# A change to a kernel

A Trainium2 kernel in Tile. Each change is traced through the code before it is run; then its result is given, and at the end why.

## The inputs

From the reference program:

~~~python
D_MODEL = 1024
BATCH = 1
SEQ = 1024
DEPTH = 1
DEC_BATCH = 1
DEC_SEQ = 64
PAST_LEN = 256
CHUNK = 64
N_META = 16
D_MIX = D_MODEL
H_GDN = 4
GDN_DK = 128
GDN_DV = 128
CONV_W = 4
CONV_DIM = H_GDN * (2 * GDN_DK + GDN_DV)
H_MLA = 4
Q_LORA = 384
KV_LORA = 256
DN = 128
DR = 64
DV_MLA = 128
ROPE_BASE = 10000.0
SM_SCALE = (DN + DR) ** -0.5
QB = 128
D_FF = 2816
EPS = 1e-6
L2_EPS = 1e-6
PROJ_SIZES = (CONV_DIM, H_GDN * GDN_DV, H_GDN, H_GDN, Q_LORA, KV_LORA, DR)
N_PROJ = sum(PROJ_SIZES)
kernel_name = 'hymba_gdn_mla_macaron_stream_step'
_drawn_inputs = setup_inputs
def setup_inputs(seed: int = 0) -> dict:
    key = jax.random.key(seed)
    ks = iter(jax.random.split(key, 40))
    f32 = jnp.float32
    nrm = lambda shape, scale: jax.random.normal(next(ks), shape, f32) * scale
    gain = lambda shape: 1.0 + 0.05 * jax.random.normal(next(ks), shape, f32)
    a_log = jnp.log(jax.random.uniform(next(ks), (DEPTH, H_GDN), f32, 1.0, 16.0))
    dt = jnp.exp(jax.random.uniform(next(ks), (DEPTH, H_GDN), f32, np.log(1e-3), np.log(1e-1)))
    dt_bias = dt + jnp.log(-jnp.expm1(-dt))
    return {
        'x_prompt': nrm((BATCH, SEQ, D_MODEL), 1.0),
        'x_sample': nrm((DEC_BATCH, DEC_SEQ, D_MODEL), 1.0),
        'cache_mla_ckv': nrm((DEPTH, DEC_BATCH, N_META + PAST_LEN, KV_LORA), 1.0),
        'cache_mla_krope': nrm((DEPTH, DEC_BATCH, N_META + PAST_LEN, DR), 1.0),
        'state_gdn': nrm((DEPTH, DEC_BATCH, H_GDN, GDN_DK, GDN_DV), GDN_DK ** -0.5),
        'state_conv': nrm((DEPTH, DEC_BATCH, CONV_W - 1, CONV_DIM), 1.0),
        'meta': nrm((N_META, D_MODEL), 1.0),
        'ffn1_norm': gain((DEPTH, D_MODEL)),
        'ffn1_wg': nrm((DEPTH, D_MODEL, D_FF), D_MODEL ** -0.5),
        'ffn1_wu': nrm((DEPTH, D_MODEL, D_FF), D_MODEL ** -0.5),
        'ffn1_wd': nrm((DEPTH, D_FF, D_MODEL), D_FF ** -0.5),
        'mix_norm': gain((DEPTH, D_MODEL)),
        'w_in': nrm((DEPTH, D_MODEL, N_PROJ), D_MODEL ** -0.5),
        'conv_w': nrm((DEPTH, CONV_W, CONV_DIM), CONV_W ** -0.5),
        'a_log': a_log,
        'dt_bias': dt_bias,
        'gdn_norm': gain((DEPTH, GDN_DV)),
        'q_norm': gain((DEPTH, Q_LORA)),
        'kv_norm': gain((DEPTH, KV_LORA)),
        'w_uq': nrm((DEPTH, Q_LORA, H_MLA * (DN + DR)), Q_LORA ** -0.5),
        'w_ukv': nrm((DEPTH, KV_LORA, H_MLA * (DN + DV_MLA)), KV_LORA ** -0.5),
        'w_out': nrm((DEPTH, D_MIX, D_MODEL), D_MIX ** -0.5),
        'ffn2_norm': gain((DEPTH, D_MODEL)),
        'ffn2_wg': nrm((DEPTH, D_MODEL, D_FF), D_MODEL ** -0.5),
        'ffn2_wu': nrm((DEPTH, D_MODEL, D_FF), D_MODEL ** -0.5),
        'ffn2_wd': nrm((DEPTH, D_FF, D_MODEL), D_FF ** -0.5),
        'final_norm': gain((D_MODEL,)),
    }
def setup_inputs(seed=0):
    import zlib
    import numpy as np
    out = dict(_drawn_inputs(seed))
    spreads = {}
    factors = {'gdn_norm': 2.834, 'q_norm': 8.0, 'ffn2_norm': 3.066}
    for name, (base, spread) in spreads.items():
        noise = np.random.default_rng([zlib.crc32(name.encode()), seed]).standard_normal(out[name].shape)
        drawn = base * np.exp(spread * noise) if base else spread * noise
        out[name] = jnp.asarray(drawn.astype(out[name].dtype))
    for name, factor in factors.items():
        out[name] = (out[name] * factor).astype(out[name].dtype)
    return out
~~~

## The kernel

This version passes the check below. Parts that the changes do not touch are left out, as marked.

~~~python
from contextlib import ExitStack
import math
from collections import Counter
import numpy as np
import concourse.bass as bass
import concourse.tile as tile
from concourse import mybir
F32 = mybir.dt.float32
F32R = mybir.dt.float32r
I32 = mybir.dt.int32
AF = mybir.ActivationFunctionType
ALU = mybir.AluOpType
# ... lines 13 to 18 left out
NF = DFF // P
# ... lines 20 to 22 left out
T_ = NS + NM + NPR
NC = 272
EPS = 1e-6
NEG = -1e30
H = 4
DK = 128
SM = float((128 + 64) ** -0.5)
CH = [(0, 336), (336, 384), (720, 384)]
# ... lines 31 to 79 left out
def f32(ap):
    return ap.bitcast(F32)
# ... lines 82 to 88 left out
def rsqrt(s, wk, dst, src, n, w, scale, eps, pool=False):
    V, G = s.nc.vector, s.nc.gpsimd
# ... lines 91 to 106 left out
def norm_chunk(s, c, X, x, src, free, gain, wk, ready, have=lambda k: lambda: 0.0, mixed=True):
    nc, T = s.nc, s.tasks
    off, w = CH[c]
    V, G = nc.vector, nc.gpsimd
# ... lines 111 to 145 left out
    nc, T = s.nc, s.tasks
# ... lines 147 to 155 left out
def take_in(s, t, src, X, wk, hp, ss, fl, after=(), squares=(), before=()):
    nc, T = s.nc, s.tasks
# ... lines 158 to 161 left out
    pool, tags, size, bufs = (s.wdp, ("wdh", "wdl"), DM, 2) if t % 8 < 4 else (hp, ("hh", "hl"), T_, 3)
# ... lines 163 to 192 left out
def take_norm(s, c, ss, X, x, gain, wk, fl, ready):
    yield 0, fl.wait(*CT[c])
    yield from norm_chunk(s, c, X, x, ss, (), gain, wk, ready, lambda k: fl.wait(*[(t, k // 4) for t in CT[c]]), c > 0)
def final_turn(s, c, h, XG, fl, bs, after=()):
    nc, T = s.nc, s.tasks
# ... lines 198 to 206 left out
    nc, T = s.nc, s.tasks
# ... lines 208 to 225 left out
    pool, bufs, size, name = s.pools[tag]
    ys = [f32(pool.tile([P, size], F32R, tag=name + g, name="fy", bufs=bufs))[:, :DM] for g in "hl"]
    ys.append(s.wp.tile([P, DM], F32, tag="raw", name="fy", bufs=s.raw_bufs))
# ... lines 229 to 241 left out
    T.free(tag, of=ys[1])
# ... lines 243 to 245 left out
    for dst, src in parts:
# ... lines 247 to 253 left out
class Clock:
    def __init__(self, nc):
        self.nc = nc
        self.at = dict.fromkeys(("tensor", "vector", "scalar", "gpsimd", "sync"), 0.0)
        self.done = {}
        self.used = {}
        self.rings = {}
        self.free = {}
        self.last = 0.0
# ... lines 263 to 272 left out
    def lag(self, *tiles):
        return max(0.0, self.complete(*tiles) - self.at["tensor"])
    def complete(self, *tiles):
        return max(self.done[x.tensor.name][0] for x in tiles) + 0.2
    def when(self, have, key):
        def f():
            x = have.get(key)
            return None if x is None else self.complete(*(x if isinstance(x, tuple) else (x,)))
        return f
    def cost(self, eng, op, out, ins):
        n = max(math.prod(x.shape[1:]) for x in ins + [out])
        if eng == "tensor":
            n = math.prod(out.shape[1:])
            k = 2 if self.at["tensor"] < 6.8 else 1
# ... lines 287 to 290 left out
    def note(self, eng, op, args, kw):
        aps = [x for x in list(args) + list(kw.values()) if hasattr(x, "tensor")]
        outs = [aps[0]] + ([kw["accum_out"]] if "accum_out" in kw else [])
        ins = [x for x in aps[1:] if x is not kw.get("accum_out")]
        t = 0.0
        for x in ins:
            if x.tensor.name in self.done:
                end, by = self.done[x.tensor.name]
                t = max(t, end + (LATENCY[by].get(eng, 0.2) if by != "sync" else 0.1))
        for x in outs:
            if x.tensor.name in self.free:
                t = max(t, self.used.get(self.free.pop(x.tensor.name), 0.0) + 0.2)
        if op == "dma_start":
            t = max(t, self.at[eng])
            size = math.prod(aps[0].shape) * 4
            self.at[eng] = t + max(0.45, size / 359e3)
            end = t + 2.6 + size / 270e3
            by = "sync"
        else:
            t = max(t, self.at[eng])
# ... lines 311 to 315 left out
            end = self.at[eng] = t + self.cost(eng, op, aps[0], ins)
        for x in outs:
            self.done[x.tensor.name] = (end, by)
        for x in outs + ins:
            self.used[x.tensor.name] = max(end, self.used.get(x.tensor.name, 0.0))
        if eng != "sync" or "dram" not in str(aps[0].space).lower():
            self.last = max(self.last, end)
# ... lines 323 to 344 left out
class Tasks:
# ... lines 346 to 348 left out
        self.tasks = []
    def add(self, gen, rank):
        i = next((i for i, t in enumerate(self.tasks) if t[0] > rank), len(self.tasks))
        self.tasks.insert(i, [rank, gen, self.clock.at["tensor"], (), ()])
    def take(self, *names):
        for n in names:
            self.idle[n].pop(0)
    def free(self, *names, of=None):
        for n in names:
            self.idle[n].append(self.clock.used[of.tensor.name] + 0.2 if of is not None else self.clock.last)
            self.idle[n].sort()
# ... lines 360 to 372 left out
    def step(self):
        ck = self.clock
        now = ck.at["tensor"]
# ... lines 376 to 384 left out
        ck.at["tensor"] = max(ck.at["tensor"], t)
        ck.last = ck.at["tensor"]
# ... lines 387 to 393 left out
        x[2] = ck.at["tensor"] + w[0] if w else ck.last + 0.1
        x[3] = [y for y in r if isinstance(y, str)]
        x[4] = [y for y in r if callable(y)]
CAPS = {"sg": 4, "nt": 4, "hf": 2, "h": 3, "wd": 2, "wh": 1, "xr": 8, "ol": 2, "rawh": 1, "dg": 1, "b": 8, "raw": 2, "w": 3, "wz": 1, "wk": 2, "ext": 2, "cv": 2, "u0": 3, "u1": 3, "u2": 3, "zs": 4, "M": 4,
# ... lines 398 to 403 left out
    def __init__(self, tag, src, a, n, raw="raw"):
        self.tag, self.src, self.a, self.n, self.raw = tag, src, a, n, raw
# ... lines 406 to 409 left out
def weights(s, items):
    nc, T = s.nc, s.tasks
    raws = []
    for i, x in enumerate(items):
        while len(raws) < len(items) and (len(raws) < i + 2 or items[len(raws)].raw != "raw"):
            y = items[len(raws)]
            yield 0, y.raw
            T.take(y.raw)
            if y.raw == "raw":
                raws.append(s.wp.tile([P, 1024], F32, tag="raw", name="raw", bufs=s.raw_bufs)[:, :y.a * y.n])
            else:
                raws.append(f32(s.fh.tile([P, T_], F32R, tag="hh", name="raw", bufs=CAPS["h"]))[:, :y.a * y.n])
            d = raws[-1].rearrange("p (a n) -> p a n", n=y.n)
            for dst, ap in y.src if isinstance(y.src, list) else [(lambda d: d, y.src)]:
                nc.sync.dma_start(dst(d), ap)
        yield nc.lag(raws[i]), x.tag, lambda: 0.0 if x.tag in s.pools else None
# ... lines 426 to 431 left out
        nc.scalar.copy(h, raws[i])
        yield
        getattr(nc, x.lo).tensor_tensor(l, raws[i], f32(h), ALU.subtract)
# ... lines 435 to 439 left out
    def add(self, name, t=0.0):
        self[name] = t
# ... lines 442 to 451 left out
def ffn(s, X, xs, W, wk, hp, ready, order, after):
    nc, T = s.nc, s.tasks
    V, A = nc.vector, nc.scalar
    wg, wu, wd = W
# ... lines 456 to 466 left out
    def gated(j, c, b):
# ... lines 468 to 476 left out
        A.copy(h, f[:, :w])
        yield
        V.tensor_tensor(l, f[:, :w], f32(h), ALU.subtract)
        T.free("hf")
        fl.add((j, c), nc.complete(*hs[j]))
    def product(w, c, out, j, last):
# ... lines 483 to 488 left out
        if last:
            T.free("w")
        T.add(out(j, c, b), -1)
    def passes(bs, ws, movs, first, last):
        for i, (x, y) in enumerate(PASSES):
            for c in range(3):
                nc.tensor.matmul(bs[c][:, :CH[c][1]], ws[x], movs[c][y], start=(first and i == 0), stop=(last and i == 2))
# ... lines 496 to 505 left out
    def gu(j, skip=False):
        if not skip:
            yield from all_chunks(wg[j], silu, j)
# ... lines 509 to 511 left out
        yield from all_chunks(wu[j], gated, j)
# ... lines 513 to 529 left out
    for c in range(3):
        for i, (w, out, j) in enumerate(((wg[0], silu, 0), (wu[0], gated, 0), (wg[1], silu, 1))):
            T.add(product(w, c, out, j, c == 2), 50 + 3 * c + i)
    yield from gu(1, True)
    for j in range(2, NF, 2):
        yield from gu(j)
        yield from down(j - 2)
        if j < NF - 2:
            yield from gu(j + 1)
# ... lines 539 to 542 left out
    for c in order:
        o, w = CH[c]
        yield from product(wg[j + 1], c, silu, j + 1, c == order[-1])
        yield from product(wu[j + 1], c, gated, j + 1, c == order[-1])
# ... lines 547 to 557 left out
F = 276
NPL = 5
def pieces(c):
    return [(t, max(TT[t][0], F * c), min(sum(TT[t]), F * c + F)) for t in (2 * c, 2 * c + 1, 2 * c + 2)]
STEPS = (("P1", "A0", 0, "B"), ("P5", "S0", 3, "D"), ("P6", "S1", 4, "B"), ("P3", "T1", 2, "D"),
         ("P7", "T0", 5, "B"), ("P2", "A1", 1, "E"), ("P4", "B1", 6, "B"))
class Halves:
    def __init__(self, px, p):
        self.px, self.p = px, p
        self.h, self.l = {}, {}
    def new(self, k, dtype=F32):
        return self.px.tile([P, 4, F], dtype, tag=f"s{self.p}{k}", name=f"s{self.p}{k}")
    def high(self, nc, i, src, tile=None):
        self.h[i] = tile or self.new(i, F32R)
        nc.scalar.copy(self.h[i], src)
    def low(self, eng, i, src, tile=None):
        self.l[i] = tile or self.new(7 + i, F32R)
        eng.tensor_tensor(self.l[i], src, f32(self.h[i]), ALU.subtract)
def in_rows(s, t, src, xr, dst, ss, fl, rank, before=(), after=()):
    nc, T = s.nc, s.tasks
# ... lines 578 to 588 left out
    for h in range(2):
# ... lines 590 to 593 left out
        to = [(dst(c, h)[:, :, lo - F * c:hi - F * c], lo - o, hi - o) for c in range(4) for i, lo, hi in pieces(c) if i == t]
        T.add(in_out(s, to, b, h, lambda h=h: fl.add((t, h))), rank)
# ... lines 596 to 599 left out
def in_out(s, to, b, h, done):
    nc = s.nc
    for dst, lo, hi in to:
        (nc.scalar.copy if h else nc.vector.tensor_copy)(dst, b.rearrange("p (k t) -> p k t", k=4)[:, :, lo:hi])
    s.tasks.free("b")
    done()
    return
    yield
def norm_pair(s, p, ss, src, x, raw, more, gain, wk, waits, ready, spill, free):
    nc, T = s.nc, s.tasks
    V = nc.vector
    raws = None
# ... lines 612 to 614 left out
    for i in (0, 1):
# ... lines 616 to 625 left out
        for gi, (t, lo, hi) in enumerate(pieces(c)):
# ... lines 627 to 630 left out
        raws = raws or raw()
        for h in (0, 1):
            yield nc.lag(rb), waits(c, h)
            at, dst = src(c, h), raws[2 * i + h]
            for k in range(4):
                V.scalar_tensor_tensor(dst[:, k, :], rb[:, :F], gain[:, 4 * h + k:4 * h + k + 1], at[:, k, :], ALU.mult, ALU.mult)
# ... lines 637 to 639 left out
            if op < 7 or more:
                x.high(nc, op, dst, more and op == 7 and more(0))
                yield nc.lag(dst)
                low(op, dst, more and op == 7 and more(1))
        if not p:
            spill(c)
    B11, B21, B12, B22 = raws
    X3, X4 = x.new(4), x.new(5)
    V.tensor_tensor(X3, B12, B11, ALU.subtract)
    x.high(nc, 3, X3)
    yield nc.lag(X3)
    V.tensor_tensor(X4, B22, X3, ALU.subtract)
# ... lines 652 to 654 left out
    V.tensor_tensor(B12, B22, B12, ALU.subtract)
    V.tensor_tensor(B11, B21, X4, ALU.subtract)
# ... lines 657 to 664 left out
class Ring:
    def __init__(self, s, name, tiles):
        self.s, self.name, self.tiles, self.n = s, name, tiles, 0
        s.tasks.caps[name] = len(tiles)
        s.tasks.idle[name] = [0.0] * len(tiles)
    def take(self):
        self.s.tasks.take(self.name)
        self.n += 1
        return self.tiles[(self.n - 1) % len(self.tiles)]
    def more(self, tile):
        T = self.s.tasks
        self.tiles.append(tile)
        self.n = 1
        T.caps[self.name] += 1
        T.idle[self.name].append(T.clock.at["tensor"])
def half_loads(s, seq, wg, wu, rings, raw):
    nc = s.nc
    for e, (j, ps) in enumerate(seq):
        for n, w, k in (("rA", wg, 0), ("rL", wu, 0), ("rH", wu, 4)):
            yield 0, n
# ... lines 685 to 703 stand in the diff
        for i, n in enumerate("AB"):
            h, l = (rings["A"] if n == "A" else to).take()
            rs = [(raw[e, "rA"], slice(0, 1024))]
            if i:
                yield 0, nc.when(raw, (e, "rL")), nc.when(raw, (e, "rH"))
                rs = [(raw[e, "r" + x], slice(o, o + 512)) for x, o in (("L", 0), ("H", 512))]
            for x, o in rs:
                A.copy(h[:, o], x)
            yield nc.lag(h)
            for x, o in rs:
                V.tensor_tensor(l[:, o], x, f32(h[:, o]), ALU.subtract)
            W[e, n] = h, l
            T.free(*(("rL", "rH") if i else ("rA",)))
    for e in range(NPL, len(seq)):
        yield 0, "rT", nc.when(raw, (e, "rA")), nc.when(raw, (e, "rL"))
        a0, a1 = [raw[e, "rA"][:, o:o + 512] for o in (0, 512)]
        b0 = raw[e, "rL"]
        t0 = rings["rT"].take()
        V.tensor_tensor(t0, a0, b0, ALU.subtract)
        yield 0, "A"
        ah, al = rings["A"].take()
        A.copy(ah, raw[e, "rA"])
        yield nc.lag(ah), nc.when(raw, (e, "rH"))
        b1 = raw[e, "rH"]
        V.tensor_tensor(b0, b0, b1, ALU.add)
        V.tensor_tensor(al, raw[e, "rA"], f32(ah), ALU.subtract)
        for i in (0, 1):
            W[e, f"A{i}"] = ah[:, 512 * i:512 * i + 512], al[:, 512 * i:512 * i + 512]
# ... lines 732 to 741 stand in the diff
        yield 0, "B", nc.when(raw, (e, "rH"))
        h, l = rings["B"].take()
        nc.scalar.copy(h, raw[e, "rH"])
        yield nc.lag(h), nc.when(W, (e, "S0"))
        nc.vector.tensor_tensor(l, raw[e, "rH"], f32(h), ALU.subtract)
        W[e, "B1"] = h, l
        T.free("rH")
def plain_steps(s, js, W, x, ready, tmp, hd, done):
    nc, T = s.nc, s.tasks
    V, A = nc.vector, nc.scalar
    hbs = []
    def gated(e, c, bs):
        yield 0, "sg"
        T.take("sg")
        t = tmp.tile([P, 384], F32, tag="sg", name="sg", bufs=CAPS["sg"])[:, :F]
        A.activation(t, bs[0][:, :F], AF.Silu)
        T.free("b")
        yield nc.lag(t), lambda: nc.complete(bs[1]) if len(bs) > 1 else None
        if not c:
            T.take("hb")
# ... lines 762 to 764 left out
        if c:
            yield nc.lag(hbs[e])
            nc.sync.dma_start(hd[js[e]][:, :2 * F], hbs[e])
            T.free("hb", of=hbs[e])
            done.add((js[e], 0), nc.complete(hbs[e]) + 3.0)
    for c, e in [(0, 0), (0, 1), (1, 0), (1, 1)] + [(c, e) for e in range(2, NPL) for c in (0, 1)]:
        bs = []
        for n in "AB":
            yield 0, "b", nc.when(W, (e, n))
            b = grab(s)
            for k in range(8):
# ... lines 776 to 778 left out
                mm3(nc, b[:, :F], [w[:, k * P:k * P + P] for w in W[e, n]], (x.h[op][:, k % 4, :], x.l[op][:, k % 4, :]), k == 0, k == 7)
# ... lines 780 to 784 left out
def half_steps(s, seq, W, x, ready, tmp, hd, done, hooks):
    nc, T = s.nc, s.tasks
    V, A = nc.vector, nc.scalar
    last = {"S1": "S", "T0": "T", "A1": "A", "B1": "B"}
# ... lines 789 to 797 left out
    def first(b, t, hb, fl, p, j):
# ... lines 799 to 803 left out
        nc.sync.dma_start(hd[j][:, 2 * F * p:2 * F * p + 2 * F], hb)
        T.free("hb", of=hb)
        done.add((j, p), nc.complete(hb) + 3.0)
    for e, (j, ps) in list(enumerate(seq))[NPL:]:
        bs, sn, hbs, fl = {}, {}, {}, Flags()
        for name, op, i, bk in STEPS:
            for p in ps:
                new = name in ("P1", "P5", "P2")
                tag = {"P1": "sg", "P5": "nt", "P6": ("sg", "nt")[p]}.get(name)
                need = ["b"] * new + [tag] * (tag is not None) + ["hb"] * (name == "P7")
                yield (0, *need, ready.wait((p, i)), nc.when(W, (e, op)))
# ... lines 815 to 817 left out
                w, y = W[e, op], (x[p].h[i], x[p].l[i])
                for k in range(4):
                    for n, (u, v) in enumerate(PASSES):
                        nc.tensor.matmul(b[:, :F], w[u][:, k * P:k * P + P], y[v][:, k, :], start=(new and k + n == 0), stop=(k + n == 5), skip_group_check=not new)
                if tag:
                    T.take(tag)
                    t = sn[p, name] = tmp.tile([P, 384], F32, tag=tag, name="sn", bufs=CAPS[tag])[:, :F]
                    A.copy(t, b[:, :F])
# ... lines 826 to 840 left out
            if op in last:
                T.free(last[op] + "!" * (e == len(seq) - 1))
        if e in hooks:
            hooks[e]()
def down_loads(s, wd, slots, W, raws):
    nc, T = s.nc, s.tasks
    n = len(raws)
    def load(j):
        yield 0, "raw"
        T.take("raw")
        raws.append(s.wp.tile([P, 1024], F32, tag="raw", name="raw", bufs=s.raw_bufs))
        nc.sync.dma_start(raws[-1], wd[j * P:(j + 1) * P, :])
    for j in range(NF):
        if n <= j + 1 < NF:
            yield from load(j + 1)
        name, tiles = slots[j]
        yield nc.lag(raws[j]), name
        T.take(name)
        h, l = tiles()
        nc.scalar.copy(h, raws[j])
        yield nc.lag(h)
        nc.vector.tensor_tensor(l, raws[j], f32(h), ALU.subtract)
        W[j] = tuple(t.rearrange("p (k n) -> p k n", n=P) for t in (h, l))
        if j >= n:
            T.free("raw")
def inner_loads(s, hd, raw, slots, done, hs):
    nc, T = s.nc, s.tasks
    raws = []
    def load(g):
        yield 0, "ir", done.wait(*[(2 * g + i, p) for i in (0, 1) for p in (0, 1)])
        T.take("ir")
        raws.append(raw(g))
        for i in (0, 1):
            nc.sync.dma_start(raws[g][:, i, :], hd[2 * g + i])
    yield from load(0)
    for g in range(NF // 2):
        if g + 1 < NF // 2:
            yield from load(g + 1)
        name, tiles = slots(g)
        yield nc.lag(raws[g]), name
        T.take(name)
        h, l = tiles()
        for i in (0, 1):
            nc.scalar.copy(h[:, i, :], raws[g][:, i, :])
            yield nc.lag(h)
            nc.vector.tensor_tensor(l[:, i, :], raws[g][:, i, :], f32(h[:, i, :]), ALU.subtract)
# ... lines 887 to 889 left out
def down(s, R, x4, W, hs, free, last_group, after):
    nc, T = s.nc, s.tasks
    def evac(g, m, bs):
        X = x4[m] if g == 0 and m < len(x4) else R[:, m, :]
        for c, (o, w) in enumerate(CH):
# ... lines 895 to 899 left out
    def ready(j):
        return nc.when(W, j), nc.when(hs, j)
    for g in range(0, NF - 2, 2):
        for m in range(8):
            yield (0, "b", "b", "b", *ready(g), *ready(g + 1))
            bs = [grab(s) for c in range(3)]
            for i in (0, 1):
                for n, (x, y) in enumerate(PASSES):
                    for c, (o, w) in enumerate(CH):
                        nc.tensor.matmul(bs[c][:, :w], W[g + i][x][:, m, :], hs[g + i][y][:, o:o + w], start=(i + n == 0), stop=(i == 1 and n == 2))
# ... lines 910 to 915 left out
    for c, (o, w) in enumerate(CH):
        for m in range(8):
            yield (0, "b", *ready(g), *ready(g + 1))
            b = grab(s)
            for i in (0, 1):
                mm3(nc, b[:, :w], [t[:, m, :] for t in W[g + i]], [t[:, o:o + w] for t in hs[g + i]], i == 0, i == 1)
            T.add(after(c, m, b), -1)
def start(ctx, tc, cst, vecs, raw_bufs=2, w_bufs=3):
# ... lines 924 to 928 left out
    s.tasks = Tasks(nc, CAPS)
    s.pc = ctx.enter_context(tc.tile_pool(name="const", bufs=1))
    s.wp = ctx.enter_context(Pool(nc, tc.tile_pool(name="wp", bufs=1)))
    s.ps = ctx.enter_context(Pool(nc, tc.tile_pool(name="ps", bufs=8, space=PSUM)))
    s.dram = ctx.enter_context(tc.tile_pool(name="dram", bufs=1, space=DRAM))
# ... lines 934 to 937 left out
    s.at = {}
    r = 0
    for name, ap in vecs:
        s.at[name] = s.vec[:, r:r + ap.shape[0]]
        r += ap.shape[0]
    return s
def start2(s, cst, vecs, wk):
    nc, T = s.nc, s.tasks
# ... lines 946 to 948 left out
    at = 0
    for i, vs in enumerate((vecs[:1], vecs[1:])):
# ... lines 951 to 962 left out
        nc.vector.tensor_copy(s.vec[:, at:at + r], b[:, :r])
        T.free("b")
        at += r
def resid(s, c, m, b, X, accs, wk, then, scale):
    nc, T = s.nc, s.tasks
# ... lines 968 to 979 left out
    yield from square(s, c, m, X, accs, wk)
# ... lines 981 to 984 left out
    nc, T = s.nc, s.tasks
# ... lines 986 to 998 left out
    nc, T = s.nc, s.tasks
# ... lines 1000 to 1029 left out
    nc, T = s.nc, s.tasks
# ... lines 1031 to 1043 left out
def gate_tile(s, t, n, b, wk):
    nc, T = s.nc, s.tasks
# ... lines 1046 to 1050 left out
    nc.scalar.copy(q[:n], b[:n, 8:392])
# ... lines 1052 to 1066 left out
def rope(s, wk, dst, src, t, n, a):
# ... lines 1068 to 1071 left out
    lo, hi = dst[:, :, 0:32], dst[:, :, 32:64]
# ... lines 1073 to 1078 left out
    nc.vector.tensor_tensor(lo, lo, t1[:n], ALU.subtract)
    nc.vector.tensor_tensor(hi, hi, t2[:n], ALU.add)
def gates(s, wk, a_log, dt_bias):
    nc, T = s.nc, s.tasks
    gp = s.gp
    V, A = nc.vector, nc.scalar
    def tmp(n, shape=(P, 9, 4)):
        return wk.tile(list(shape), F32, name=n)
# ... lines 1087 to 1132 left out
    V.tensor_tensor(s.ed, s.gl, s.gc, ALU.subtract)
# ... lines 1134 to 1142 left out
    for i, a in enumerate((s.gc, s.beta, s.eg)):
# ... lines 1144 to 1159 left out
    nc, T = s.nc, s.tasks
# ... lines 1161 to 1186 left out
    nc, T = s.nc, s.tasks
    V = nc.vector
# ... lines 1189 to 1195 left out
        V.tensor_copy(e[:, 0:3], s.at["state"].rearrange("p (r j) -> p r j", r=3)[:, :, j])
# ... lines 1197 to 1247 left out
def gdn_group(s, h, c, got, M, state, wk, outs):
    nc, T = s.nc, s.tasks
    V, G, A = nc.vector, nc.gpsimd, nc.scalar
# ... lines 1251 to 1253 left out
    take, free = T.take, T.free
# ... lines 1255 to 1258 left out
        return wk.tile(list(shape), dt, tag=tag, name=f"{name}g{h}{c}", bufs=bufs)
# ... lines 1260 to 1380 left out
    def expand(name, src, tag):
        dst = hold(name, tag=tag)
# ... lines 1383 to 1387 left out
        X = tl("Xp", (P, 3, 32), bufs=2)
# ... lines 1389 to 1405 left out
    X = hold("X")
# ... lines 1407 to 1416 left out
    X = hold("X")
# ... lines 1418 to 1489 left out
    on = hold("on")
# ... lines 1491 to 1498 left out
    of = fl(tl("of", tag="on"))
# ... lines 1500 to 1506 left out
def store(s, dst, src, tag=None):
# ... lines 1508 to 1510 left out
        s.tasks.free(tag, of=src)
def pair(pool, name, shape, bufs=1):
    return tuple(pool.tile(list(shape), F32R, tag=f"{name}{i}", name=f"{name}{i}", bufs=bufs) for i in "hl")
def put(s, parts, done=None):
    nc = s.nc
    for dst, src, scale in parts:
# ... lines 1517 to 1521 left out
    for dst, src, scale in parts:
# ... lines 1523 to 1530 left out
    nc, T = s.nc, s.tasks
# ... lines 1532 to 1546 left out
    nc, T = s.nc, s.tasks
# ... lines 1548 to 1561 left out
    for r0, nr, seq, o0 in rows_out(t):
# ... lines 1563 to 1571 left out
    nc, T = s.nc, s.tasks
# ... lines 1573 to 1599 left out
    nc, T = s.nc, s.tasks
# ... lines 1601 to 1608 left out
def query_split(s, c, k, tk, tag, cqs, fl):
    nc, T = s.nc, s.tasks
# ... lines 1611 to 1617 left out
    nc.scalar.copy(hi, tk)
    yield nc.lag(hi)
    nc.gpsimd.tensor_tensor(lo, tk, f32(hi), ALU.subtract)
    T.free(tag, of=tk)
    s.loads_left -= 1
    fl.add((c, k), nc.complete(lo))
def query_rope(s, wk, t, b):
    nc, T = s.nc, s.tasks
# ... lines 1626 to 1639 left out
    nc.scalar.copy(s.qr[:, :, o:o + n], b4)
    yield
    lo = s.qr[64:P, :, o:o + n]
    nc.vector.tensor_tensor(lo, b4[64:P], f32(lo), ALU.subtract)
# ... lines 1644 to 1653 left out
def latent_in(s, wk, i, c_ckv, c_kr, fl):
    nc, T = s.nc, s.tasks
# ... lines 1656 to 1676 left out
    nc.scalar.copy(s.krT[0][:, o:o + n], kr)
    yield
    nc.vector.tensor_tensor(s.krT[1][:64, o:o + n], kr[:64], f32(s.krT[0][:64, o:o + n]), ALU.subtract)
    yield from put(s, [([x[:, :, o:o + n] for x in s.cT], b[:, 0:256].rearrange("p (k t) -> p k t", k=2)[:, :, :n], None)])
# ... lines 1681 to 1685 left out
def mla_values(s, ws, j, tiles, fl):
    nc, T = s.nc, s.tasks
    js = slice(256 * j, 256 * j + 256)
# ... lines 1689 to 1699 left out
def value_out(s, b, i, n, js, fl):
    nc = s.nc
    nc.scalar.copy(s.v[:n, i, js], b[:n, :256])
    s.tasks.free("b")
    if i == 0:
        yield
        nc.scalar.copy(s.vm[:16, js], s.v[64:80, 0, js])
# ... lines 1707 to 1711 left out
    nc, T = s.nc, s.tasks
# ... lines 1713 to 1725 left out
def mla_attend(s, wk, h, t, kv, fl):
    nc, T = s.nc, s.tasks
    V = nc.vector
    take, free = T.take, T.free
    o, n = TT[t]
    pieces = []
    def score(dst, ks):
        mm3(nc, dst, qx, [x[:, ks] for x in kn], True, False)
        nc.tensor.matmul(dst, s.qr[:, h, o:o + n], s.krT[0][:, ks], start=False, stop=False)
        nc.tensor.matmul(dst, s.qr[:, h, o:o + n], s.krT[1][:, ks], start=False, stop=True)
    if t == 0:
        L = NC + 80
        e = [0, L]
        keys = [(0, P, 9), (P, P, 10), (2 * P, 16, 11), (NC, 80, 0)]
    else:
        L = 16 + P * t
        nb = -(-L // 512)
        q = L // nb // 2 * 2
        e = [q * i for i in range(nb)] + [L]
# ... lines 1745 to 1749 left out
    wk = wk()
# ... lines 1751 to 1753 left out
    for i in range(nb):
        b = grab(s)
        m = e[i + 1] - e[i]
        last = i == nb - 1
        if t == 0:
            score(b[:n, 0:NC], slice(T_, TA))
            score(b[:n, NC:NC + 80], slice(0, 80))
        else:
            score(b[:n, :m], slice(64 + e[i], 64 + e[i + 1]))
# ... lines 1763 to 1765 left out
        if not last:
            yield 0
    yield
    if t == 0:
        V.memset(b[0:NS, NC + NS:L], NEG)
# ... lines 1771 to 1783 left out
    for i, (b, c0, m) in enumerate(pieces):
# ... lines 1785 to 1793 left out
    V.tensor_scalar(pp[:n, :L], pp[:n, :L], rs[:n], None, ALU.mult)
# ... lines 1795 to 1802 left out
    hv = slice(P * h, P * h + P)
    def turn(i0):
        b = grab(s)
        for j, (c0, m, _) in enumerate(keys[i0:i0 + 4]):
            nc.tensor.transpose(b[:m, j * P:j * P + n], pp[:n, c0:c0 + m], s.ident[:n, :n])
        return b
    def fetch(i0, b):
        ks = keys[i0:i0 + 4]
        copy = V.tensor_copy if (i0 // 4) % 2 else nc.scalar.copy
        j = 0
        if z and i0 == 0:
            copy(pm[:16, :n], b[:16, :n])
            j = 1
        while j < len(ks):
# ... lines 1817 to 1820 left out
            copy(PT[:m, i0 + j - z:i0 + j2 - z, :n], b[:m, j * P:j2 * P].rearrange("p (a b) -> p a b", b=P)[:, :, :n])
            j = j2
        free("b")
    def weigh(i0):
        for j, (c0, m, vi) in enumerate(keys[i0:i0 + 4]):
# ... lines 1826 to 1832 left out
    for i, i0 in enumerate(i0s):
# ... lines 1834 to 1841 left out
    of = s.w2.tile([P, 384], F32, tag="of", name="mof", bufs=2)[:, :P]
    take("of")
    nc.scalar.copy(of[:, :n], ob[:, :n])
# ... lines 1845 to 1857 left out
def gdn_tasks(s, got, state_gdn, wk, outs):
    for h in range(H):
# ... lines 1860 to 1863 left out
    nc, T = s.nc, s.tasks
# ... lines 1865 to 1870 left out
def out_split(s, c, k, o, tag, XH, XL, ready):
# ... lines 1872 to 1874 left out
    nc.scalar.copy(XH[:, k, :], o)
    yield nc.lag(XH)
    (nc.gpsimd if k % 2 else nc.vector).tensor_tensor(XL[:, k, :], o, f32(XH[:, k, :]), ALU.subtract)
    ready.add((c, k), nc.complete(XL))
    s.tasks.free(tag, of=o)
# ... lines 1880 to 1882 left out
def out_proj(s, cs, xs, ws, ready, evac, cond):
    nc, T = s.nc, s.tasks
    for m in range(8):
        yield (0, split_w(nc, ws[m]), cond) + ("b",) * len(cs)
        bs = [grab(s) for c in cs]
        for k in range(8):
# ... lines 1889 to 1892 left out
            for i, (x, y) in enumerate(PASSES):
                for b, c in zip(bs, cs):
                    nc.tensor.matmul(b[:, :CH[c][1]], ws[m].w[x][:, k, :], xs[c][y][:, k, :], start=(k == 0 and i == 0), stop=(k == 7 and i == 2))
        T.free("w")
        for b, c in zip(bs, cs):
            T.add(evac(c, m, b), -1)
ET = mybir.EngineType
def layer_kernel(tc, cst, x_prompt, x_sample, cache_mla_ckv, cache_mla_krope, state_gdn, state_conv, meta,
# ... lines 1901 to 1907 left out
    vecs = [
        ("f1", rows(ffn1_norm)), ("mix", rows(mix_norm)), ("f2", rows(ffn2_norm)), ("fin", rows(final_norm[None, :])), ("qn", rows(q_norm)),
        ("gdn", rows(gdn_norm)), ("conv", conv_w.rearrange("o i (j p) -> (o i j) p", p=P)), ("state", state_conv.rearrange("o b r (j p) -> (o b r j) p", p=P))]
# ... lines 1911 to 1918 left out
    with ExitStack() as ctx:
        ctx.enter_context(tc.manual_schedule(engines={ET.PE, ET.DVE, ET.Activation, ET.Pool, ET.SP}))
        s = start(ctx, tc, cst, vecs)
        nc, T = s.nc, s.tasks
# ... lines 1923 to 1934 left out
        x1 = [s.dram.tile([P, 8, w], F32, name=f"x1_{c}") for c, (_, w) in enumerate(CH)]
        s.oT = [s.dram.tile([P, 8, w], F32, name=f"oT_{c}") for c, (_, w) in enumerate(CH)]
        s.cq = [s.dram.tile([P, 3, w], F32, name=f"cq{c}") for c, (_, w) in enumerate(CH)]
# ... lines 1938 to 1944 left out
        wx, stg, wk = left("wx"), left("stg"), left("tmp")
        x01 = [Halves(right("xs0"), 0), Halves(left("xs1"), 1)]
        s.pools.update(w=(s.wp, 3, 1024, "w"))
        s.gates_left, s.rows, s.tails_done, s.latents_left, s.queries_left, s.loads_left, s.gdn_left = 18, None, 0, 9, 9, 9, 13
        s.turn = dict.fromkeys(range(H), 0)
        s.att_left = dict.fromkeys(range(H), 9)
        s.o_left = {(c, h): 3 for c in range(3) for h in range(H)}
        s.o_done, state = Flags(), Flags()
        s.mixing = state.wait("mixing")
        got = {h: {} for h in range(H)}
        s.waste = x01[0].new(13).rearrange("p k t -> p (k t)")[:, :DM]
        nc.scalar.activation(s.waste[:, 0:1], s.ones[:, 0:1], AF.Silu)
        n1, tin = Flags(), Flags()
# ... lines 1958 to 1961 left out
        hd = [s.dram.tile([P, T_], F32, name=f"hd{j}") for j in range(NF)]
        staged = {}
        def half_of(c, h):
            if c < 2:
                return stage[c][:, 4 * h:4 * h + 4, :]
            if (c, h) not in staged:
                staged[c, h] = x01[1].new({(2, 0): 9, (2, 1): 10, (3, 0): 12, (3, 1): 4}[c, h])
            return staged[c, h]
        xr = [0, 1, 2, 3, 5, 8, 11]
        for t in range(9):
            T.add(in_rows(s, t, x_rows(t), lambda t=t: x01[1].new(xr[t % 7]), half_of, ss, tin, -4 if t < 5 else 8,
                          (tin.wait(("xr", t - 7)),) if t > 6 else (), (n1.wait((0, 0)),) if t > 4 else ()), -3 if t < 3 else -1.5 if t < 5 else 10 + t)
# ... lines 1974 to 1979 left out
        def raw_of(p):
            if p:
                return [stage[c][:, 4 * h:4 * h + 4, :] for c in (0, 1) for h in (0, 1)]
            return x01[1].new(7), x01[0].new(11), x01[0].new(6), x01[0].new(12)
        for p in (0, 1):
            T.add(norm_pair(s, p, ss, half_of, x01[p], lambda p=p: raw_of(p), None if p else lambda i: x01[1].new((6, 13)[i], F32R), s.at["f1"], wk, there, n1, spill, state.wait("plain") if p else lambda: 0.0), 5 + p)
        T.add(warm_up(s, lambda: (0, 0) in n1), 1e9)
        T.add(start2(s, cst, vecs, wk), -4)
        seq = [(j, [0]) for j in range(NPL)] + [(j, [0, 1]) for j in range(NPL, NF)] + [(j, [1]) for j in range(NPL)]
        wps = [tuple(s.wp.tile([P, 1024], F32R, tag=t, name=t, bufs=3) for t in ("wh", "wl")) for i in range(3)]
        raws = [s.wp.tile([P, 1024], F32, tag="raw", name="raw", bufs=s.raw_bufs) for i in range(2)]
        wxs = [wx.tile([P, 1024], F32R if i < 3 else F32, tag=f"wx{i}", name=f"wx{i}") for i in range(4)]
        rings = {n: Ring(s, n, ts) for n, ts in (("A", [wps[2], wps[0]]), ("S", [wps[1]]), ("T", [(wxs[1], wxs[2])]), ("B", [(wxs[0][:, :512], wxs[0][:, 512:])]),
                                                 ("rA", [wxs[3]]), ("rL", [raws[1][:, :512]]), ("rH", [raws[1][:, 512:], raws[0][:, 512:]]), ("rT", [raws[0][:, :512]]))}
        raw, W1, Wd, hs, done = {}, {}, {}, {}, Flags()
        E = len(seq)
        assert E % 2
# ... lines 1997 to 1999 left out
            return lambda: tuple(wx.tile([P, 1024], F32R, tag=f"wx{k}", name=f"wx{k}") for k in ks)
        kinds = {"w": of_w, "x": of_x(1, 2), "y": of_x(0, 3)}
        slots = [("d" + x, kinds[x]) for x in "wwxwywxwywxwywxwywwwxy"]
        for j, n in enumerate(("A", "S!", "T!", "A!", "B!")):
            slots[j] = (n, slots[j][1])
        for n, k in (("A!", 0), ("S!", 0), ("T!", 0), ("B!", 0), ("dw", 0), ("dx", 0), ("dy", 0), ("ir", 2), ("is", 1), ("ix", 0)):
            T.idle[n] = [0.0] * k
            T.caps[n] = k
        xs = [None] * 3
        def big(px, n, w, dtype):
            return px.tile([P, 8, w], dtype, tag=n, name=n)
        def pairs(t):
            return t.rearrange("p k t -> p (k t)")[:, :2 * T_].rearrange("p (i t) -> p i t", i=2)
        def split_tiles(px, cs):
            for c in cs:
                xs[c] = tuple(big(px, f"X{x}{c}", CH[c][1], F32R) for x in "HL")
        state_px, x4, wd2 = {}, [], []
        def first_pair_done():
            right.close(1)
            px = state_px[0] = right("xpA")
# ... lines 2020 to 2028 stand in the diff
            T.add(inner_loads(s, hd, lambda g: pairs(big(px, ("XH1", "XL1")[g % 2], CH[1][1], F32)), inner_slots, done, hs), -2)
            for i in (0, 1):
                yield 0, lambda: 0.0 if (E - NPL + 1 + i, "B1") in W1 else None
# ... lines 2032 to 2039 stand in the diff
                    x4.append(t[:, i, :])
            T.add(down_loads(s, ffn1_wd[0], slots, Wd, wd2), -2)
        def inner_slots(g):
            if g % 2:
                return "ix", lambda: [pairs(big(state_px[0], f"X{x}0", CH[0][1], F32R)) for x in "HL"]
# ... lines 2045 to 2050 stand in the diff
            yield 0, lambda: 0.0 if (E - 1, "B1") in W1 else None
            T.free("raw", "raw")
        T.add(to_down(), -2)
        wv = w_in[0].rearrange("(k p) n -> p k n", p=P)
        wa = gate_weights(w_in[0])
        wh = [[Weight("wz" if kind == 3 else "w", wv[:, :, (4 * kind + h) * P:(4 * kind + h + 1) * P], 8, P) for kind in range(4)] for h in range(H)]
        wl = [Weight("w", wv[:, 3 * i:min(8, 3 * i + 3), 2440:2760], min(8, 3 * i + 3) - 3 * i, 320) for i in range(3)]
        wq = query_weights(w_uq[0])
        wkv = [key_weights(w_ukv[0], 0)] + value_weights(w_ukv[0]) + [key_weights(w_ukv[0], h) for h in range(1, H)]
        n2 = Flags()
        accs = {}
        def after1(c, m, b):
            accs.setdefault(c, [])
            def then():
                nc.sync.dma_start(x1[c], X[c])
                state.add(("x1", c))
                T.add(stats(s, c, accs[c], s.at["mix"], X[c], xs[c], wk, n2), -1)
            return resid(s, c, m, b, X[c], accs[c], wk, then, 0.5)
        X = []
        def last_group():
            split_tiles(state_px[0], (0, 1))
            T.free("w", "w", "w")
            T.add(weights(s, wa + sum(wh, []) + wl + wq), -2)
        def freed(g):
            return ["d" + "wwxwywxwywxwywxwywwwxy"[j] for j in (g, g + 1)] + ["ix" if g // 2 % 2 else "is"]
# ... lines 2076 to 2082 stand in the diff
            split_tiles(right("xp2"), (2,))
            pR = left("R")
            R = pR.tile([P, 8, T_], F32, name="R")
            s.pools["wh"] = (pR, 1, 784, "wh")
            X.extend(R[:, :, o:o + w] for o, w in CH)
            for m in range(4, 8):
                nc.sync.dma_start(R[:, m, :], x0[m])
            yield from down(s, R, x4, Wd, hs, freed, last_group, after1)
            yield from proj_gates(s, xs, wa, wk, n2)
            for h in range(H):
                yield from head_proj(s, xs, wh[h], h, got[h])
            yield 0, lambda: 0.0 if s.rows is not None else None
            lt = left("lt")
            T.add(conv_out(s, outs, s.gw), 20)
            cqs, fq = {}, Flags()
            T.add(query_in(s, cqs, fq), 50)
            yield from proj_latent(s, xs, wl, lt, kv_norm, outs)
            right.close(2)
            s.mq = right("mq")
            s.q3 = s.mq.tile([P, 3, T_], F32R, tag="q3", name="q3")
            p1, s.mw1 = right("mp1"), right("mw1")
            yield from mla_queries(s, p1, s.q3, s.mw1, wq, cqs, fq)
# ... lines 2105 to 2111 left out
            state.add("attend")
            fl.add("q")
            fl.add("mw3")
        def mix():
            yield 0, lambda: 0.0 if s.gates_left == 0 else None, state.wait(*[("x1", c) for c in range(3)]), n2.wait(*[(c, 7) for c in range(3)])
# ... lines 2117 to 2122 left out
            state.add("mixing")
            gdn_tasks(s, got, state_gdn[0, 0], s.gw, outs)
            with pool("gt") as gt:
                yield from gates(s, gt, a_log, dt_bias)
        fl, kv = Flags(), {}
        def latents():
# ... lines 2129 to 2136 left out
            yield from mla_latents(s, p2, s.w2, cache_mla_ckv[0, 0], cache_mla_krope[0, 0], fl)
# ... lines 2138 to 2141 left out
            for i in (3, 0, 1, 2):
                tiles = range(3 * i, 3 * i + 3)
                yield 0, fl.wait(*[("c", t) for t in tiles])
                yield from mla_keys(s, s.w2, wkv[0], 0, kv, (i,), fl)
                yield from mla_values(s, vw, 0, tiles, fl)
            T.free("wk", "wk")
            yield from mla_values(s, vw, 1, range(12), fl)
            T.free("wk")
            for h in range(1, H):
                yield from mla_keys(s, s.w2, wkv[2 + h], h, kv, range(4), fl)
                T.free("wk")
            state.add("keys")
# ... lines 2154 to 2156 left out
        for h in range(H):
# ... lines 2158 to 2163 left out
        def add_x1(c, m, b):
            nc.vector.tensor_tensor(s.X2[c][:, m, :], b[:, :CH[c][1]], s.X2[c][:, m, :], ALU.add)
            T.free("b")
            state.add(("o", c, m))
            return
            yield
        def after_o(c, m, b):
            acc2.setdefault(c, [])
            def then():
                T.add(stats(s, c, acc2[c], s.at["f2"], s.X2[c], s.xs2[c], s.fw2, n3), -1)
            return resid(s, c, m, b, s.X2[c], acc2[c], s.fw2, then, None)
        def squares0():
            yield 0, state.wait("out", *[("o", 0, m) for m in range(8)]), "sg", "sg"
            T.take("sg", "sg")
            a = [s.fw2.tile([P, 384], F32, tag="sg", name="acc", bufs=CAPS["sg"]) for i in (0, 1)] + [0]
            for m in range(8):
                yield from square(s, 0, m, s.X2[0], a, s.fw2)
            yield from stats(s, 0, a[:2], s.at["f2"], s.X2[0], s.xs2[0], s.fw2, n3)
        fin, XGs = Flags(), {}
        order2 = (1, 2, 0)
        def after2(c, m, b):
# ... lines 2185 to 2191 left out
            def then():
                last = c == order2[-1]
                T.add(final_chunk(s, c, sums[c], fin, bs[c], y_rows, s.fw2, "h" if c == order2[1] else "w", own), -1)
                if not last:
# ... lines 2196 to 2201 left out
            return resid_final(s, c, m, b, s.X2[c], XG, s.at["fin"], sums[c], fin, s.fw2, then, own)
        def flow2():
            yield 0, state.wait("keys", "attend"), s.o_done.wait((0, 0), (0, 1), (0, 2), (0, 3))
# ... lines 2205 to 2211 left out
            yield from out_proj(s, (0,), s.xs2, wo[0], oin, add_x1, lambda: nc.complete(s.X2[0]))
            yield 0, state.wait("out")
            yield from out_proj(s, (1, 2), s.xs2, wo[1], oin, after_o, lambda: 0.0)
            yield from ffn(s, s.X2, s.xs2, W2, s.fw2, s.fh2, n3, order2, after2)
        def after_attention():
# ... lines 2217 to 2224 left out
            for c in (1, 2):
                s.xs2.append(tuple(s.px2.tile([P, 8, CH[c][1]], F32R, name=f"X{x}{c}") for x in "HL"))
# ... lines 2227 to 2229 left out
            state.add("out")
            for c in (1, 2):
                yield from out_in(s, c, s.xs2[c], oin, s.fw2, "sg", 1.2)
# ... lines 2233 to 2239 left out
        while T.tasks:
            T.step()
# ... lines 2242 to 2248 left out
def kernel(**inputs):
    import concourse.bacc as _bacc
    from concourse.bass_utils import run_bass_kernel_spmd as _run
    nc = _bacc.Bacc("TRN2", target_bir_lowering=False, num_devices=1)
    arrays, args = {}, []
    for name, a in [("constants", constants())] + [(n, inputs[n]) for n in _INS]:
        a = np.ascontiguousarray(a)
        arrays[f"in_{name}_dram"] = a
        args.append(nc.dram_tensor(f"in_{name}_dram", a.shape, mybir.dt.from_np(a.dtype), kind="ExternalInput").ap())
    for i, shape in enumerate(_OUTS):
        args.append(nc.dram_tensor(f"out_{i}_dram", shape, F32, kind="ExternalOutput").ap())
# ... lines 2260 to 2263 left out
~~~

## The check

Each version is built for the chip and then run in the instruction-level simulator with its race detector on. The run must end, and the outputs must be finite and agree with the reference within bounds. A version can fail by a data race, a semaphore race, a deadlock, NaN or inf, wrong values, a read of memory that it has not written, or a refusal by the build. The simulator fills memory that was never written with NaN and refuses most reads of bytes that still belong to an earlier tile. Tile gives a tile its slot at its first write; tiles of one tag take their slots in the order in which the code first writes them, while other ready work may be reordered; a deadlock over slots is found when the kernel is built.

## Change 1, to the kernel above

~~~diff
--- before.py
+++ after.py
@@ -685,19 +685,20 @@
             t = rings[n].take()
             nc.sync.dma_start(t.rearrange("p (k n) -> p k n", n=P), w[:, k:k + (8 if n == "rA" else 4), j * P:(j + 1) * P])
             raw[e, n] = t
+def split_weights(s, W, e, names, srcs, dst, raws):
+    nc = s.nc
+    h, l = dst
+    for i, x in enumerate(srcs):
+        nc.scalar.copy(h[:, 512 * i:512 * i + 512], x)
+    yield nc.lag(h)
+    for i, (n, x) in enumerate(zip(names, srcs)):
+        o = slice(512 * i, 512 * i + 512)
+        nc.vector.tensor_tensor(l[:, o], x, f32(h[:, o]), ALU.subtract)
+        W[e, n] = h[:, o], l[:, o]
+    s.tasks.free(*raws)
 def half_weights(s, seq, rings, raw, W):
     nc, T = s.nc, s.tasks
     V, A = nc.vector, nc.scalar
-    def split(names, srcs, dst, raws):
-        h, l = dst
-        for i, (n, x) in enumerate(zip(names, srcs)):
-            A.copy(h[:, 512 * i:512 * i + 512], x)
-        yield nc.lag(h)
-        for i, (n, x) in enumerate(zip(names, srcs)):
-            o = slice(512 * i, 512 * i + 512)
-            V.tensor_tensor(l[:, o], x, f32(h[:, o]), ALU.subtract)
-            W[e, n] = h[:, o], l[:, o]
-        T.free(*raws)
     for e in range(NPL):
         to = rings["TS"[e % 2]]
         yield 0, to.name, nc.when(raw, (e, "rA"))
@@ -732,10 +733,13 @@
         yield nc.lag(al, b0)
         V.tensor_tensor(a0, b0, a0, ALU.subtract)
         yield nc.lag(a0), "S"
-        yield from split(("S0", "S1"), (b0, a0), rings["S"].take(), ("rL",))
+        yield from split_weights(s, W, e, ("S0", "S1"), (b0, a0), rings["S"].take(), ("rL",))
         V.tensor_tensor(a1, a1, a0, ALU.subtract)
-        yield nc.lag(a1), "T"
-        yield from split(("T0", "T1"), (t0, a1), rings["T"].take(), ("rT", "rA"))
+        raw[e, "T"] = t0, a1
+def third_weights(s, seq, rings, raw, W):
+    for e in range(NPL, len(seq)):
+        yield 0, "T", s.nc.when(raw, (e, "T"))
+        yield from split_weights(s, W, e, ("T0", "T1"), raw[e, "T"], rings["T"].take(), ("rT", "rA"))
 def last_weights(s, seq, rings, raw, W):
     nc, T = s.nc, s.tasks
     for e in range(NPL, len(seq)):
@@ -2020,9 +2024,9 @@
             xt = right("xt")
             for n, w in (("rA", 1024), ("rL", 512)):
                 rings[n].more(xt.tile([P, w], F32, name=f"{n}2"))
-            for n, x in (("S", "H"), ("T", "L")):
-                t = big(px, f"X{x}0", CH[0][1], F32R).rearrange("p k t -> p (k t)")
-                rings[n].more((t[:, :1024], t[:, 1024:2048]))
+            t = [big(px, f"X{x}0", CH[0][1], F32R if x == "H" else F32).rearrange("p k t -> p (k t)") for x in "HL"]
+            rings["T"].more((t[0][:, :1024], t[0][:, 1024:2048]))
+            rings["rT"].more(t[1][:, :512])
             T.add(early(px, xt), -2)
         def early(px, xt):
             yield 0, lambda: 0.0 if (E - NPL + 1, "S0") in W1 else None
@@ -2032,8 +2036,8 @@
                 t = xt.tile([P, 1024], F32, name=f"r{i}")
                 nc.sync.dma_start(t, ffn1_wd[0, i * P:(i + 1) * P, :])
                 wd2.append(t)
-            for x in "HL":
-                yield 0, lambda: 0.0 if (E - 2 + (x == "L"), "S0") in W1 else None
+            for x in "LH":
+                yield 0, lambda: 0.0 if x == "L" and (E - 2, "T1") in W1 else state.get("last step")
                 t = pairs(big(px, f"X{x}0", CH[0][1], F32))
                 for i in (0, 1):
                     nc.sync.dma_start(t[:, i, :], x0[len(x4)])
@@ -2045,6 +2049,7 @@
             return "is", lambda: [pairs(stg.tile([P, 8, F], F32R, tag=f"st{i}", name=f"st{i}")) for i in (0, 1)]
         T.add(half_loads(s, seq, *[w[0].rearrange("(k p) n -> p k n", p=P) for w in (ffn1_wg, ffn1_wu)], rings, raw), -2)
         T.add(half_weights(s, seq, rings, raw, W1), -2)
+        T.add(third_weights(s, seq, rings, raw, W1), -2)
         T.add(last_weights(s, seq, rings, raw, W1), -2)
         def to_down():
             T.take("raw", "raw", "w", "w", "w")
@@ -2076,7 +2081,7 @@
         def flow():
             yield from plain_steps(s, range(NPL), W1, x01[0], n1, wk, hd, done)
             state.add("plain")
-            yield from half_steps(s, seq, W1, x01, n1, wk, hd, done, {E - NPL - 1: first_pair_done})
+            yield from half_steps(s, seq, W1, x01, n1, wk, hd, done, {E - NPL - 1: first_pair_done, E - 2: lambda: state.add("last step", nc.at["tensor"])})
             yield 0, lambda: 0.0 if 1 in Wd else None
             left.close(1)
             right.close(1)
~~~

### Trace

1. Hunks in order.
 - `split` becomes the module-level generator `split_weights(s, W, e, names, srcs, dst, raws)`. It writes ring tiles and `W`, and frees ring names.
 - `half_weights` calls it for S only, then stores `raw[e, "T"] = t0, a1`. The new `third_weights` waits for "T" and that pair, splits T0/T1, and frees "rT" and "rA".
 - `first_pair_done`: the XH0 tile (F32R, [128, 8, 336]) now extends ring T. The XL0 tile (now F32) extends ring rT by 512 columns. Ring S keeps one tile.
 - `early`: the residual loads go L then H, with new conditions.
 - `third_weights` is added as a task of rank -2.
 - A second hook at `E - 2` adds the flag "last step".

2. Names and arguments. `half_weights` passes `s, W, e, ("S0", "S1"), (b0, a0), rings["S"].take(), ("rL",)`, matching the signature; `e` was a closure before and is a parameter now. `s.nc` is the `Clock`, which has `at`, so `nc.at["tensor"]` resolves. `Flags` has `add(self, name, t=0.0)` storing `self[name] = t`, and `n1` is tested with `in`. `state.get("last step")` thus gives None or a time, the form the other callables return. `nc.when(raw, (e, "T"))` accepts a tuple: `isinstance(x, tuple)`. Both tiles in it have a `done` entry, t0 and a1 each being written by the VectorE subtract before the store. Names close.

3. Numbers. `NF` = 2816/128 = 22 and `NPL` = 5, so `seq` has 5 + 17 + 5 = 27 entries and E = 27. Half steps run e = 5 to 26. The hooks fire after e = 21 (`E - NPL - 1`) and e = 25 (`E - 2`).

4. First trips. For e = 0 to 4, `half_weights` takes "T" for even e and "S" for odd e. `third_weights` starts at e = 5 and needs `raw[5, "T"]`, which is stored only after the plain loop. Ring T therefore is never taken out of order by two tasks. At e = 5, rT gives `raws[0][:, :512]`; t0 = a0 - b0. S is split from b0 and a0, "rL" is freed, a1 is reduced by a0, and the pair is stored. Could a0 or a1 be overwritten before the T split? Both lie in rA, which `T.free(*raws)` releases only after the subtracts that read it. The same holds for t0 in rT.

5. Before the hook rT has one tile, so `half_weights` for e+1 stops at `yield 0, "rT"` until `third_weights` has split e. That needs T, freed after P7 of e-1. P7 of e-1 uses weights already split, so the chain has no cycle. The rA load for e+1 waits for the same release as it did inside the old serial code.

6. Ring order after `more`. It appends the tile and sets `self.n = 1`, so the next take gets the new tile. Which e does this hit for T? T is freed after P7 of e = 21 for both pairs, then P2 and P4 yield four more times before the hook. S22 can be taken after P6 of 21. Its split (two 512-column ScalarE copies, two VectorE subtracts) plus one more subtract is about 3.5 µs, against P3 and P7 for two pairs, 48 matmuls of 276 columns, about 5.6 µs. So `raw[22, "T"]` stands when T is freed, and rank -2 takes T22 on the base tile before the hook. Then T23 = XH0, T24 = base, T25 = XH0, T26 = base.

7. The same for rT. T22's split frees rT and rA together, after P7 of 21. rT23 also needs `nc.when(raw, (e, "rA"))` for 23. Before the hook rA has one tile, and the clock charges its 512 KiB load 2.6 + 524288/270e3 = 4.5 µs. With a split near 2.5 µs that makes about 7 µs, while P2 and P4 last about 5.6 µs. So rT23 falls after the hook: 23 = XL0, 24 = `raws[0]`, 25 = XL0, 26 = `raws[0]`. The margin is moderate. Part of `cost` is left out, so this is an estimate.

8. Reuse of XL0. The load for "L" goes out once `(E - 2, "T1") in W1`, that is after T of e = 25 is split. All reads of t0 in XL0 are then emitted, and e = 26 has its t0 in `raws[0]`. To take over XL0 the DMA waits only on ScalarE and VectorE work already in their queues, so the sync queue cannot be caught in a cycle here.

9. Reuse of XH0. The load for "H" waits for "last step", added after every matmul of e = 25 was emitted. T25 was the last user of XH0 and T26 is on `wxs[1], wxs[2]`. The new tile's first write follows the old tile's last matmul. Matmuls complete in program order by the Trainium skill's TensorE page, and the release covers all accessors in any case.

10. Are four residual rows present before `down` reads `x4[m]`? `T.add(down_loads(...))` stands after the loop over "LH", and `flow` waits for `1 in Wd`, which only `down_loads` makes. So `len(x4)` is 4 and rows 4 to 7 come into R by separate loads. The order L, H does not disturb `x0[len(x4)]`, since index and append go together. When the later F32R tiles of both tags are written depends on "ix", whose first release lies in lines left out.

11. Down slots. Slot 0 is "A": `wps[0]`, freed by e = 25 (A26 sits on `wps[2]`). Slot 1 is "S!": `wps[1]`, now the only S tile and freed at e = 26. Slot 2 is "T!": `wxs[1]` and `wxs[2]`, used by T26 and freed at e = 26. All three match the new parities.

12. `to_down` frees "raw" once `(E - 1, "B1") in W1`, and `raws[0]` holds rT for e = 26. Could T26 still be unsplit? Ring B is not extended in the printed lines, so B26 needs P4 of e = 25. S26 needs P6 of e = 25, and T26 follows about 6 µs later with its base tile already free since e = 24. P3, P7, P2 and P4 last about 11 µs, so T26 comes first.

13. Operands. t0 in XL0 is F32 SBUF written by VectorE; T h/l in XH0 is F32R with 2048 of 2688 columns used. No new space is taken: both tags and sizes existed, and no unwritten column is read.

14. Weighing. No certain fault was found. The riskiest new access is rT's XL0 under the residual load. It is closed by `(E - 2, "T1") in W1` together with `self.n = 1`, provided rT23 is taken after the hook, as step 7 estimates. If that estimate were wrong, XL0 would be retiled while e = 26 still needs it. The forecast is that the version passes.

Verdict before the run: it passes the check (chance of passing: 77 in 100).

### Result

The version passed the check. It also gave the right result on a Trainium2 chip.

## Why change 1 passed

A near version deadlocked:

~~~text
DeadlockException: Deadlock detected!
Tile XH0_5275 (needed by I-5276, InstDMACopy from kernel.py::341) is waiting for a slot of tag 'XH0' (without tag= or offset=, a tile's tag is its name) of pool 'xpA' (bufs=1); all of that tag's slots are held by XH0_4961.
If the tiles on a line above must be live at the same time, raise bufs= for their tag or give some of them another tag.
  line 2265, in kernel: with tile.TileContext(nc) as tc:
~~~

From that version to this one:

~~~diff
--- before.py
+++ after.py
@@ -2037,6 +2037,6 @@
                 nc.sync.dma_start(t, ffn1_wd[0, i * P:(i + 1) * P, :])
                 wd2.append(t)
-            for x in "HL":
-                yield 0, lambda: 0.0 if (E - 2 + (x == "L"), "S0") in W1 else None
+            for x in "LH":
+                yield 0, lambda: 0.0 if x == "L" and (E - 2, "T1") in W1 else state.get("last step")
                 t = pairs(big(px, f"X{x}0", CH[0][1], F32))
                 for i in (0, 1):
@@ -2082,5 +2082,5 @@
             yield from plain_steps(s, range(NPL), W1, x01[0], n1, wk, hd, done)
             state.add("plain")
-            yield from half_steps(s, seq, W1, x01, n1, wk, hd, done, {E - NPL - 1: first_pair_done})
+            yield from half_steps(s, seq, W1, x01, n1, wk, hd, done, {E - NPL - 1: first_pair_done, E - 2: lambda: state.add("last step", nc.at["tensor"])})
             yield 0, lambda: 0.0 if 1 in Wd else None
             left.close(1)
~~~

The easiest break is reusing the XH0 slot, which ring T borrows until P7 of e = 25. `rings["T"].more(...)` hands it out, by the trace's count to T23 and T25. `early` then retiles the same bufs=1 tag, and its first write is a sync DMA. By the language's rule that DMA gets the slot only once every accessor of the old tile is done.

In the near version, H went first, as soon as `(E - 2, "S0") in W1`. S0 of 25 is split before T25 is, so the DMA was emitted ahead of T25's copies, subtracts and matmuls into the old tile. The message names the wait: XH0_5275, needed by I-5276 (InstDMACopy), while XH0_4961 holds the slot. It does not name the instructions that hold XH0_4961; likely they are T25's later accesses, which cannot finish behind that DMA.

The passing version loads L first, after `(E - 2, "T1") in W1`, when the last split reading t0 in XL0 has been emitted. H waits for `state.get("last step")`, set by the `E - 2` hook after the last matmul of e = 25. T26 takes the base tile, so no later turn of ring T uses the borrowed XH0 tile.

The rule comes from the language and the message: a borrowed tile must not be retiled while a use of it still to be emitted depends on the new tile's first write or on work queued behind that write.

The trace in hindsight. The forecast was right. Step 9 decided it: XH0 is reloaded only after "last step", and T25 is its last user, which is what the near version broke.

Step 12 is false: "P3, P7, P2 and P4 last about 11 µs". Entry 25 has `ps` = [1], so those are 4 × 12 = 48 matmuls, about 5.6 µs. Against its own 6 µs for T26, that margin is not shown.

Steps 6, 7 and 12 rest on estimates, with part of `cost` left out; the pass fits the ring parities of 6 and 7. Step 10's remark on "ix" rests on left-out lines. The pass settles the doubt on XL0 for this build.

To carry over. When a ring borrows a tile that is later retiled under the same single-buffer tag, check that the new tile's first write is emitted after the last read of the ring's last use, counting ring turns by hand.
